# A change to a kernel

A Trainium2 kernel in raw Bass. Each change is traced through the code before it is run; then its result is given, and at the end why.

## The inputs

From the reference program:

~~~python
D_MODEL = 1024
BATCH = 1
SEQ = 256
DEPTH = 1
D_MIX = 2 * D_MODEL
EPS = 1e-6
NEG_INF = -1e30
ATT_WIDTH = D_MIX // 4
ATT_HEAD_DIM = 64
ATT_HEADS = ATT_WIDTH // ATT_HEAD_DIM
MOBA_BLOCK = 256
MOBA_TOPK = 3
MOBA_Q_CHUNK = 32
SSM_WIDTH = D_MIX // 2
SSM_HEAD_DIM = 64
SSM_HEADS = SSM_WIDTH // SSM_HEAD_DIM
SSM_GROUPS = 2
SSM_STATE = 128
SSM_CONV = 4
SSM_CHUNK = 128
SSM_CONV_DIM = SSM_WIDTH + 2 * SSM_GROUPS * SSM_STATE
MLSTM_WIDTH = D_MIX // 4
MLSTM_HEAD_DIM = 128
MLSTM_HEADS = MLSTM_WIDTH // MLSTM_HEAD_DIM
MLSTM_CONV = 4
MLSTM_CHUNK = 128
FFN_HIDDEN = 11 * D_MODEL // 4
FFN_CONV = 3
PROJ_SIZES = (ATT_WIDTH, ATT_WIDTH, ATT_WIDTH,
              SSM_WIDTH, SSM_CONV_DIM, SSM_HEADS,
              2 * MLSTM_WIDTH, MLSTM_WIDTH, MLSTM_WIDTH,
              MLSTM_HEADS, MLSTM_HEADS)
P_IN = sum(PROJ_SIZES)
kernel_name = "hybrid_moba_ssd_mlstm_convglu"
~~~

The reference program's inputs, by name, type and shape:

~~~text
x: float32 [1, 256, 1024]
norm1_w: float32 [1, 1024]
w_in: float32 [1, 1024, 6168]
q_norm_w: float32 [1, 64]
k_norm_w: float32 [1, 64]
ssm_conv_w: float32 [1, 4, 1536]
ssm_conv_b: float32 [1, 1536]
ssm_dt_bias: float32 [1, 16]
ssm_a_log: float32 [1, 16]
ssm_d: float32 [1, 16]
ssm_norm_w: float32 [1, 1024]
mlstm_conv_w: float32 [1, 4, 1024]
mlstm_conv_b: float32 [1, 1024]
mlstm_i_bias: float32 [1, 4]
mlstm_f_bias: float32 [1, 4]
mlstm_norm_w: float32 [1, 512]
w_out: float32 [1, 2048, 1024]
norm2_w: float32 [1, 1024]
ffn_w_up: float32 [1, 1024, 5632]
ffn_conv_w: float32 [1, 3, 2816]
ffn_conv_b: float32 [1, 2816]
ffn_w_down: float32 [1, 2816, 1024]
~~~

## The kernel

This version passes the check below. Parts that the changes do not touch are left out, as marked.

~~~python
from contextlib import ExitStack
import concourse.bass as bass
from concourse import mybir
F32 = mybir.dt.float32
F32R = mybir.dt.float32r
ACT = mybir.ActivationFunctionType
ALU = mybir.AluOpType
AX = mybir.AxisListType
P = 128
EPS = 1e-6
NEG = -1e30
def columns(D, SH):
    AW, SW = D // 2, D
    MW = D // 2
# ... lines 15 to 21 left out
    GC = 512
# ... lines 23 to 25 left out
def build(nc, A, out):
    _, T, D = A["x"].shape
    NT = T // P
    KD = D // P
    AW, DH = D // 2, 64
    AH = AW // DH
    SW = D
    SH, NG = SW // 64, 2
    MW = D // 2
    MH = MW // P
    FH = A["w_down"].shape[0] * 2
    FC = FH // P
    FJ = FC // 2
    GC = 512
# ... lines 40 to 42 left out
    assert (T, D, SH, AH, MH) == (256, 1024, 16, 8, 4) and FC % 2 == 0 and FJ % 2 == 1
    GROUPS, _, _ = columns(D, SH)
# ... lines 45 to 49 left out
    NR = 3
    with ExitStack() as ctx:
# ... lines 52 to 55 left out
        x_sb = sb("x_sb", [P, NT, D])
        wraw = sb("wraw", [P, NR, 2048])
        whi = sb("whi", [P, NR, 2048], F32R)
        wlo = sb("wlo", [P, NR, 2048], F32R)
        hT_hi = sb("hT_hi", [P, KD, T], F32R)
        hT_lo = sb("hT_lo", [P, KD, T], F32R)
        mixT_hi = sb("mixT_hi", [P, 8, T], F32R)
        mixT_lo = sb("mixT_lo", [P, 8, T], F32R)
        xn = sb("xn", [P, NT, D])
# ... lines 65 to 88 left out
        w24 = seg_b[:, 2 * P:2 * P + KD * 68].rearrange("p (k n) -> p k n", k=KD)
# ... lines 90 to 105 left out
        w24hi, w24lo = (m[:, :, :].rearrange("p c t -> p (c t)")[:, 0:KD * 68].rearrange("p (k n) -> p k n", k=KD)
# ... lines 107 to 115 left out
        gT_hi = mixT_hi[:, 0:4, :].rearrange("p (a i) t -> p a i t", a=2)
        gT_lo = mixT_lo[:, 0:4, :].rearrange("p (a i) t -> p a i t", a=2)
        pj = [ctx.enter_context(nc.psum_tensor(f"pj{i}", [P, 1024], F32)) for i in range(2)]
        mx = [ctx.enter_context(nc.psum_tensor(f"mx{i}", [P, 1024], F32)) for i in range(2)]
        bank = [mx[0][:, 0:512], mx[0][:, 512:1024], mx[1][:, 0:512], mx[1][:, 512:1024]]
        four = mx[1][:, :].rearrange("p (b x) -> p b x", b=2)[:, :, 0:2 * VA] \
            .rearrange("p b (h e) -> p b h e", e=VA)[:, :, :, 0:P + 1]
        def four_of(ap):
            return ap.rearrange("p (b h) e -> p b h e", b=2)[:, :, :, 0:P + 1]
        C_DT, C_LD, C_DTE, C_EL = (0, 16), (32, 48), 64, 80
        C_G, C_ENM, C_WI = (96, 100), (104, 108), 112
        p_n1, p_n2, p_scw, p_scb, p_mcw, p_mcb, p_mn, p_sn = 0, 8, 16, 64, 76, 108, 116, 120
        p_fcw, p_fcb, p_qn = P, P + 3 * FC, P + 4 * FC
        p_b3 = p_qn + 2
# ... lines 130 to 136 stand in the diff
            seg_exp seg_masked mt_ready y_ps y_added
            kt_ps ktok_ready sc_ps sw_ready cst_ps cst_copied num0_ps nu_part int1_ps int1_done num1_ps
            h_ready mnorm_sq mnorm_ssq mnorm_rt ml_rows mlT_ps mlT_hi mlT_lo
            qk_sq qk_ms qk_rt qk_rows qkT_ps qk_normed s_ps p_masked p_exp p_scaled pT_ps pT_copied o_ps att_hi att_lo
            yg_ready yg_ssq yg_ms yg_rt ssm_rows ssmT_ps ssmT_hi ssmT_lo
            x2_ps x2_ready ssq2 ms2 rt2 x2_rows h2_ps h2_hi h2_lo
            gbase gtap gconv gact gprod ghi glo last_ps res_ready out_done""".split()
        s = type("Signals", (), {name: sem(name) for name in names})
        wdma = [s.wdma0, s.wdma1, s.wdma2]
        w0_in = [s.w0_in0, s.w0_in1, s.w0_in2, s.w0_in3]
        ld_rows = nc.dram_tensor("ld_rows", [1, SH * T], F32)
        m_rows_d = nc.dram_tensor("m_rows_d", [1, MH * T], F32)
        block = ctx.enter_context(nc.Block())
        def in_unit(u):
            return A["w_in"][u * P:(u + 1) * P, :]
        def out_unit(i):
            return A["w_out"][i * P:(i + 1) * P, :]
        def up_unit(j, half):
            return A["w_up"][bass.ds(j * (2 * P) + half * P, P), :]
        def down_unit(j):
            return A["w_down"][bass.ds(j * P, P), :]
        def step_unit(i, c):
            return i * 3 + (U_FFN + 2 + c)
        def step_slot(c):
            return (U_FFN + 2 + c) % NR
        def landed(u):
            return 16 * (u // NR + (1 if u % NR else 0))
        def step_landed(i, c):
            return i * 16 + landed(U_FFN + 2 + c)
        def up_count(i):
            return U_FFN + 2 if isinstance(i, int) and i == 0 else i * 3 + (U_FFN + 1)
        def ffn_steps(eng, step):
            step(0, 0, first=True)
            with eng.Fori(0, (FJ - 3) // 2) as m:
                step(m * 2 + 1, 1)
# ... lines 172 to 179 stand in the diff
                eng.wait_ge(s.lo_done, u - 1 - sum(v < u for v in POOL_UNITS))
            else:
                eng.wait_ge(s.lo_done, u + (-1 - len(POOL_UNITS)))
        def hi_count(u):
            return u - 1 if isinstance(u, int) else u + -1
        @block.sync
        def _(sp):
            def slot_free(u):
                if not isinstance(u, int) or u >= NR:
                    lo_ready(sp, u - NR)
            def keep_rows():
                sp.wait_ge(s.rows_mx, 1)
                sp.dma_start(ld_rows.ap().rearrange("o (r t) -> (o r) t", t=T), ld[:, :]).then_inc(s.rows_kept, 16)
                sp.dma_start(m_rows_d.ap().rearrange("o (r t) -> (o r) t", t=T), mrow[:, :]).then_inc(s.rows_kept, 16)
            def spread_m():
                sp.wait_ge(s.rows_kept, 32)
                sp.dma_start(Wm_b[:, 0:1024], m_rows_d.ap().to_broadcast([P, MH * T])).then_inc(s.mb_spread, 16)
            def spread_ld(j):
                if j >= 2:
                    sp.wait_ge(s.y_ps, j - 1)
                sp.dma_start(seg_b[:, (j % 2) * 1024:(j % 2 + 1) * 1024],
                             ld_rows.ap()[:, j * 1024:(j + 1) * 1024].to_broadcast([P, 4 * T])).then_inc((s.ldb_even, s.ldb_odd)[j % 2], 16)
# ... lines 202 to 216 stand in the diff
                slot_free(U_OUT + i)
                sp.dma_start(wraw[:, (U_OUT + i) % NR, :], out_unit(i)).then_inc(wdma[(U_OUT + i) % NR], 16)
            def load_up(u, slot, j, half):
                slot_free(u)
                sp.dma_start(wraw[:, slot, :], up_unit(j, half)).then_inc(wdma[slot], 16)
            def load_down(u, slot, j):
                slot_free(u)
                sp.dma_start(wraw[:, slot, :], down_unit(j)).then_inc(wdma[slot], 16)
            for half in range(2):
                load_up(U_FFN + half, (U_FFN + half) % NR, 0, half)
            with sp.Fori(0, FJ - 1) as i:
                for half in range(2):
                    load_up(step_unit(i, half), step_slot(half), i + 1, half)
                load_down(step_unit(i, 2), step_slot(2), i)
            load_down(step_unit(FJ - 1, 0), step_slot(0), FJ - 1)
            sp.wait_ge(s.res_ready, 2)
            sp.dma_start(out[0, 0:P, :], x_sb[:, 0, :]).then_inc(s.out_done, 16)
            for half in range(2):
                cs = slice(half * 512, (half + 1) * 512)
                sp.wait_ge(s.res_ready, 3 + half)
                sp.dma_start(out[0, P:T, cs], x_sb[:, 1, cs]).then_inc(s.out_done, 16)
            sp.wait_ge(s.out_done, 16 * 3)
        NCONST = 9
        @block.gpsimd
        def _(pool):
            n = [0]
            def const(ins):
                n[0] += 1
                ins.then_inc(s.consts, 1)
                pool.wait_ge(s.consts, n[0])
            const(pool.memset(epsc[:, :], EPS))
            const(pool.memset(ident[:, :], 0.0))
            const(pool.affine_select(out=ident[:, :], in_=ident[:, :], compare_op=ALU.not_equal, fill=1.0, base=0,
                                     pattern=[[-1, P]], channel_multiplier=1))
            const(pool.memset(ones[:, :], 1.0))
            const(pool.memset(vaug[:, :, :, P:VA], 1.0))
            const(pool.memset(cmask[:, :], 0.0))
            const(pool.affine_select(out=cmask[:, 0:P], in_=cmask[:, 0:P], compare_op=ALU.is_ge, fill=NEG, base=0,
                                     pattern=[[-1, P]], channel_multiplier=1))
            const(pool.affine_select(out=cmask[:, P:384], in_=cmask[:, P:384], compare_op=ALU.is_ge, fill=NEG, base=P,
# ... lines 257 to 266 stand in the diff
                                        ALU.subtract).then_inc(s.lo_pool, 1)
            for u in POOL_UNITS:
                if u < 10:
                    split(u)
            pool.wait_ge(s.w_exp, MH * NT)
            wv = Wm_b[:, 0:1024].rearrange("p (a t) -> p a t", t=P)
            pool.affine_select(out=wv, in_=wv, compare_op=ALU.is_ge, fill=0.0, base=0,
                               pattern=[[0, MH * NT], [1, P]], channel_multiplier=-1).then_inc(s.w_sel, 1)
            for u in POOL_UNITS:
                if 10 <= u < 13:
                    split(u)
            for j in range(4):
                pool.wait_ge(s.seg_exp, 4 * NT * (j + 1))
                gv = seg_b[:, (j % 2) * 1024:(j % 2 + 1) * 1024].rearrange("p (a l) -> p a l", l=P)
# ... lines 281 to 286 left out
        def _(act):
            def split(u, slot=None, count=None):
                if slot is None:
                    slot, count = u % NR, landed(u)
                act.wait_ge(wdma[slot], count)
                if not isinstance(u, int) or u >= NR:
                    act.wait_ge(s.unit_done, u - NR + 1)
                nc.scalar.copy(whi[:, slot, :], wraw[:, slot, :]).then_inc(s.hi_done, 1)
            def row_norm(ready, ssq, ms, rt, col, between=None):
                for t in range(NT):
# ... lines 297 to 299 left out
                    nc.scalar.activation(junk, x_sb[:, t, :], ACT.Square,
# ... lines 301 to 304 left out
            def transposed_hi(ps_sem, hi_sem, dst, pcol, banks, only=None):
                for b in range(banks) if only is None else [only]:
                    act.wait_ge(ps_sem, b + 1)
# ... lines 308 to 313 left out
            def conv_params(g, b, i, tap):
                c = (g - 3 if g >= 3 else g) * 4 + 2 * b + i
                return (p_mcw + 8 * tap + c, p_mcb + c) if g >= 3 else (p_scw + 12 * tap + c, p_scb + c)
            def conv_base(g, b):
                group_computed(g)
                if g:
                    act.wait_ge(s.conv_act, 2 * g + b - 1)
                for i in range(2):
                    w, bias = conv_params(g, b, i, 3)
                    k = 2 * b + i
                    nc.scalar.activation(acc[:, b, i, :], pj[g % 2][:, k * T:(k + 1) * T], ACT.Identity,
                                         bias=par[:, bias:bias + 1], scale=par[:, w:w + 1]).then_inc(s.conv_base, 1)
            def conv_act(g, b):
                act.wait_ge(s.conv_done, 2 * g + b + 1)
# ... lines 328 to 333 stand in the diff
                act.wait_ge(s.rows_v, 1)
                nc.scalar.activation(r_l, r_v, ACT.Ln).then_inc(s.rows_l, 1)
            def rows_exps():
                act.wait_ge(s.rows_mx, 1)
                nc.scalar.activation(r_dec[:, 0:P], ld[:, 0:P], ACT.Exp, bias=ld[:, P - 1:P], scale=-1.0).then_inc(s.rows_ex, 1)
                nc.scalar.activation(r_dec[:, P:T], ld[:, P:T], ACT.Exp).then_inc(s.rows_ex, 1)
                nc.scalar.activation(r_enm, r_enm, ACT.Exp, scale=-1.0).then_inc(s.rows_ex, 1)
                nc.scalar.activation(r_wi[:, P:T], mrow[:, P:T], ACT.Exp, bias=mstart[:, 0:1], scale=-1.0).then_inc(s.rows_ex, 1)
            def w_exp():
                act.wait_ge(s.mb_spread, 16)
                act.wait_ge(s.cols_ready, 3)
                for h in range(MH):
                    for c in range(NT):
                        nc.scalar.activation(Wm[:, h, c, :], Wm[:, h, c, :], ACT.Exp, scale=-1.0,
                                             bias=cols[:, C_G[c] + h:C_G[c] + h + 1]).then_inc(s.w_exp, 1)
            def bc_copy():
                act.wait_ge(s.bc_ps, 2)
                nc.scalar.copy(cb_b[:, :], bank[0]).then_inc(s.bc_copied, 1)
                nc.scalar.copy(btok[:, :, :].rearrange("p g n -> p (g n)"), bank[1][:, 0:NG * P]).then_inc(s.bc_copied, 1)
            def st_copy():
                act.wait_ge(s.st_ps, 1)
                nc.scalar.copy(st_b[:, :], mx[1][:, :]).then_inc(s.st_copied, 1)
# ... lines 356 to 361 left out
            def mv_copy():
                group_computed(G_MV)
                nc.scalar.copy(vaug[:, :, :, 0:P],
                               pj[G_MV % 2][:, :].rearrange("p (c h d) -> p c h d", c=NT, h=MH)).then_inc(s.mv_ready, 1)
            def cst_copy():
                act.wait_ge(s.cst_ps, 1)
                nc.scalar.copy(four_of(Cst), four).then_inc(s.cst_copied, 1)
            def nu0_copy():
                act.wait_ge(s.num0_ps, 1)
                nc.scalar.copy(four_of(nu[:, 0, :, :]), four).then_inc(s.nu_part, 1)
# ... lines 372 to 382 left out
            def av_copy():
                group_computed(G_AV)
                nc.scalar.copy(v_att, pj[G_AV % 2][:, :].rearrange("p (c n) -> p c n", c=NT)).then_inc(s.av_ready, 1)
# ... lines 386 to 397 left out
            def pT_copy(h):
# ... lines 399 to 401 left out
                nc.scalar.copy(pT[:, h % 4, :], bank[2][:, 0:384]).then_inc(s.pT_copied, 1)
            def att_hi(r):
                act.wait_ge(s.o_ps, 2 * r + 2)
                nc.scalar.copy(mixT_hi[:, r, :], bank[3][:, 0:T]).then_inc(s.att_hi, 1)
# ... lines 406 to 409 left out
                act.wait_ge(s.mnorm_ssq, c + 1)
                nc.scalar.activation(stat[:, 8 + 4 * c:12 + 4 * c], stat[:, 8 + 4 * c:12 + 4 * c], ACT.Sqrt).then_inc(s.mnorm_rt, 1)
            def y_norm():
                for c in range(NT):
                    act.wait_ge(s.yg_ready, c + 1)
                    if c:
                        act.wait_ge(s.yg_ssq, NG * c)
                    for g in range(NG):
                        nc.scalar.activation(junk[:, g * GC:(g + 1) * GC], xn[:, c, g * GC:(g + 1) * GC], ACT.Square,
                                             accum_out=stat[:, 16 + 2 * c + g:17 + 2 * c + g]).then_inc(s.yg_ssq, 1)
                act.wait_ge(s.yg_ms, 1)
                nc.scalar.activation(stat[:, 20:24], stat[:, 20:24], ACT.Sqrt).then_inc(s.yg_rt, 1)
            jobs, first_jobs = {}, {}
            def at(slot, job, *args):
# ... lines 424 to 430 stand in the diff
            for g in range(NCONV):
                for b in range(2):
                    at(2 * g + 3, conv_act, g, b)
            at(3, rows_exps)
            at(7, w_exp)
            at(10, bc_copy)
            at(11, st_copy)
            at(12, mv_copy)
            for j in range(4):
                at((11, 12, 16, 17)[j], seg_exp, j)
            at(14, qk_square, G_AQ)
            at(15, qk_root, 0)
            at(16, qk_evac, 0)
            at(16, qk_square, G_AK)
# ... lines 445 to 468 left out
            first_at(24, z_evac, 1)
            first_at(24, att_hi, 1)
            first_at(25, att_hi, 2)
            first_at(26, att_hi, 3)
            at(24, transposed_hi, s.mlT_ps, s.mlT_hi, mixT_hi[:, 4:8, :], p_mn, 2)
            at(24, pT_copy, 6)
            at(24, pT_copy, 7)
            at(25, y_norm)
            at(27, transposed_hi, s.ssmT_ps, s.ssmT_hi, hT_hi, p_sn, 4)
            def piece_hi(u, k):
                if u == 0:
                    act.wait_ge(w0_in[k], 16)
                else:
# ... lines 482 to 493 stand in the diff
            nc.scalar.activation(junk, x_sb[:, 0, :], ACT.Square, accum_out=stat[:, 0:1]).then_inc(s.ssq1_0, 1)
            for t in range(NT):
                act.wait_ge((s.ssq1_0, s.ssq1_1)[t], 1)
                nc.scalar.activation(stat[:, 2 + t:3 + t], stat[:, t:t + 1], ACT.Sqrt, bias=epsc[:, 0:1], scale=1.0 / D).then_inc(s.rt1, 1)
            piece_hi(0, 0)
            act.wait_ge(s.par_in, 16)
            piece_hi(0, 1)
            for b in range(4):
                transposed_hi(s.hT_ps, s.hi_T, hT_hi, p_n1, 4, b)
                if b < 2:
                    piece_hi(0, 2 + b)
                if b == 2:
                    piece_hi(1, 0)
# ... lines 507 to 528 left out
            def gate_hi(i, b):
                act.wait_ge(s.gprod, i + 1)
                nc.scalar.copy(gT_hi[:, b, :, :], glu).then_inc(s.ghi, 1)
# ... lines 532 to 548 left out
        def _(dve):
# ... lines 550 to 560 left out
            def split(u, slot=None):
                if isinstance(u, int) and u in POOL_UNITS:
                    return
                if slot is None:
                    slot = u % NR
                dve.wait_ge(s.hi_done, hi_count(u))
                nc.vector.tensor_tensor(wlo[:, slot, :], wraw[:, slot, :], whi[:, slot, :].bitcast(F32),
                                        ALU.subtract).then_inc(s.lo_done, 1)
            def row_norm(ssq, ms, rt, rows, col, before=None):
                for t in range(NT):
# ... lines 571 to 574 left out
                    nc.vector.tensor_scalar(r, stat[:, col + t:col + t + 1], 1.0 / D, EPS, ALU.mult, ALU.add).then_inc(ms, 1)
                    dve.wait_ge(rt, t + 1)
                    link(nc.vector.reciprocal(r, r))
                    nc.vector.tensor_scalar(xn[:, t, :], x_sb[:, t, :], r, None, ALU.mult).then_inc(rows, 1)
            def transposed_lo(hi_sem, lo_sem, dst_hi, dst_lo, pcol, banks, only=None):
                for b in range(banks) if only is None else [only]:
                    dve.wait_ge(hi_sem, 2 * b + 2)
                    for i in range(2):
                        c = 2 * b + i
                        nc.vector.scalar_tensor_tensor(out=dst_lo[:, c, :], in0=bank[b][:, i * T:(i + 1) * T],
                                                       scalar=par[:, pcol + c:pcol + c + 1], in1=dst_hi[:, c, :].bitcast(F32),
                                                       op0=ALU.mult, op1=ALU.subtract).then_inc(lo_sem, 1)
            def rows_softplus():
                dve.wait_ge(s.small_ps, 1)
                mark(nc.vector.tensor_scalar(r_u[:, 0, :], bank[0][0:16, 0:T], bias3[0:16, 0:1], None, ALU.add))
                link(nc.vector.tensor_scalar(r_u[:, 1, :], bank[0][32:48, 0:T], -1.0, None, ALU.mult))
                mark(nc.vector.tensor_scalar(r_u[0:4, 1, :], r_u[0:4, 1, :], bias3[0:4, 1:2], None, ALU.subtract))
                link(nc.vector.tensor_scalar(r_li, bank[0][64:68, 0:T], bias3[64:68, 2:3], None, ALU.add))
                nc.vector.scalar_tensor_tensor(out=r_e, in0=r_u, scalar=-1.0, in1=r_u, op0=ALU.mult, op1=ALU.max).then_inc(s.rows_abs, 1)
# ... lines 594 to 596 left out
                link(nc.vector.scalar_tensor_tensor(out=r_e, in0=r_v, scalar=1.0, in1=r_e, op0=ALU.subtract, op1=ALU.subtract))
                dve.wait_ge(s.rows_l, 1)
                link(nc.vector.tensor_tensor(r_l, r_l, r_e, ALU.subtract))
                link(nc.vector.scalar_tensor_tensor(out=r_u, in0=r_u, scalar=0.0, in1=r_l, op0=ALU.max, op1=ALU.add))
            def rows_scans():
                dve.wait_ge(s.expa_r, 1)
                link(nc.vector.tensor_scalar(r_dta, r_u[:, 0, :], expa[:, 0:1], -1.0, ALU.mult, ALU.mult))
                for c in range(NT):
                    q = slice(c * P, (c + 1) * P)
                    mark(nc.vector.tensor_tensor_scan(ld[:, q], ones[:, :], r_dta[:, q], 0.0, ALU.mult, ALU.add))
                    mark(nc.vector.tensor_tensor_scan(r_cumf[:, q], ones[0:4, :], r_u[0:4, 1, q], 0.0, ALU.mult, ALU.subtract))
                settled()
                link(nc.vector.tensor_tensor(r_g, r_li, r_cumf, ALU.subtract))
                link(nc.vector.tensor_tensor_scan(mrow[:, 0:P], ones[0:4, :], r_g[:, 0:P], 0.0, ALU.mult, ALU.max))
                link(nc.vector.tensor_tensor(mstart[:, :], r_cumf[:, P - 1:P], mrow[:, P - 1:P], ALU.add))
                link(nc.vector.tensor_tensor_scan(mrow[:, P:T], ones[0:4, :], r_g[:, P:T], mstart[:, 0:1], ALU.mult, ALU.max))
                nc.vector.tensor_tensor(r_enm, r_cumf, mrow[:, :], ALU.add).then_inc(s.rows_mx, 1)
            def rows_dec():
                dve.wait_ge(s.rows_ex, 4)
                nc.vector.tensor_tensor(r_dec[:, 0:P], r_dec[:, 0:P], r_u[:, 0, 0:P], ALU.mult).then_inc(s.rows_sc, 1)
            def cols_copy():
                dve.wait_ge(s.cols_ps, 1)
                nc.vector.tensor_scalar(cols[:, C_LD[0]:C_DTE], bank[0][:, C_LD[0]:C_DTE], -1.0, None, ALU.mult).then_inc(s.cols_ready, 1)
                nc.vector.tensor_copy(cols[:, 0:C_LD[0]], bank[0][:, 0:C_LD[0]]).then_inc(s.cols_ready, 1)
                nc.vector.tensor_copy(cols[:, C_DTE:116], bank[0][:, C_DTE:116]).then_inc(s.cols_ready, 1)
            def conv_taps(g, b):
                dve.wait_ge(s.conv_base, 4 * g + 2 * b + 2)
                for back in (1, 2, 3):
                    for i in range(2):
# ... lines 626 to 628 left out
                        ins = nc.vector.scalar_tensor_tensor(out=acc[:, b, i, back:T], in0=pj[g % 2][:, k * T:(k + 1) * T - back],
                                                             scalar=par[:, w:w + 1], in1=acc[:, b, i, back:T],
                                                             op0=ALU.mult, op1=ALU.add)
# ... lines 632 to 637 left out
            def xs_evac(c, half):
                dve.wait_ge(s.xs_ps, 2 * c + half + 1)
                ps = bank[2 * c + half].rearrange("p (h d) -> p h d", h=8)
                cs = slice(half * GC, (half + 1) * GC)
                def of(ap):
                    return ap.rearrange("p (h d) -> p h d", h=8)
                nc.vector.tensor_tensor(of(xn[:, c, cs]), ps, heads(Dbc[:, 8 * half:8 * half + 8], 64), ALU.mult)
                if c == 0:
                    nc.vector.tensor_tensor(of(xw_b[:, cs]), ps, heads(cols[:, C_DTE + 8 * half:C_DTE + 8 * half + 8], 64), ALU.mult)
                d = C_DT[c] + 8 * half
                nc.vector.tensor_tensor(of(xdt[:, c, cs]), ps, heads(cols[:, d:d + 8], 64), ALU.mult).then_inc(s.xs_done, 1)
            def inter_evac():
                dve.wait_ge(s.inter_ps, 1)
                for g in range(NG):
                    cs = slice(g * GC, (g + 1) * GC)
                    mark(nc.vector.tensor_tensor(xw_b[:, cs].rearrange("p (h d) -> p h d", h=8),
                                                 bank[2 + g].rearrange("p (h d) -> p h d", h=8),
                                                 heads(cols[:, C_EL + 8 * g:C_EL + 8 * g + 8], 64), ALU.mult))
                settled()
                nc.vector.tensor_tensor(xn[:, 1, :], xn[:, 1, :], xw_b[:, 0:1024], ALU.add).then_inc(s.inter_done, 1)
            def mt(j):
                dve.wait_ge(s.seg_masked, j + 1)
                dve.wait_ge(s.bc_copied, 2)
                for c in range(NT):
                    cb = cbT[:, j // 2, c, :].unsqueeze(1).to_broadcast([P, 4, P])
                    nc.vector.tensor_tensor(seg[:, j % 2, c, :, :], seg[:, j % 2, c, :, :], cb, ALU.mult).then_inc(s.mt_ready, 1)
            def y_add(j):
# ... lines 665 to 667 left out
                yv = xn[:, :, 256 * j:256 * (j + 1)]
                nc.vector.tensor_tensor(yv, yv, bank[2].rearrange("p (c n) -> p c n", c=NT), ALU.add).then_inc(s.y_added, 1)
            def ktok_evac():
# ... lines 671 to 673 left out
                nc.vector.scalar_tensor_tensor(out=ktok, in0=bank[3].rearrange("p (h e) -> p h e", h=MH), scalar=SCALE_M,
                                               in1=w, op0=ALU.mult, op1=ALU.mult).then_inc(s.ktok_ready, 1)
            def sw_evac(c):
                dve.wait_ge(s.sc_ps, c + 1)
                nc.vector.scalar_tensor_tensor(out=sw[:, c, :, :], in0=bank[3].rearrange("p (h t) -> p h t", h=MH),
                                               scalar=SCALE_M, in1=Wm[:, :, c, :], op0=ALU.mult, op1=ALU.mult).then_inc(s.sw_ready, 1)
            def int1_evac():
                dve.wait_ge(s.int1_ps, 1)
                wi = cols[:, C_WI:C_WI + 4].rearrange("p (b h) -> p b h", b=2).unsqueeze(3).to_broadcast([P, 2, 2, P + 1])
                nc.vector.tensor_tensor(four_of(nu[:, 1, :, :]), four, wi, ALU.mult).then_inc(s.int1_done, 1)
# ... lines 684 to 688 left out
            def m_rows(c):
# ... lines 690 to 692 left out
                link(nc.vector.scalar_tensor_tensor(out=den, in0=raw, scalar=-1.0, in1=raw, op0=ALU.mult, op1=ALU.max))
# ... lines 694 to 696 left out
                nc.vector.tensor_tensor(nv, nv, heads(den, P), ALU.mult).then_inc(s.h_ready, 1)
            def m_ssq(c):
# ... lines 699 to 701 left out
                nc.vector.tensor_scalar(st, st, 1.0 / P, EPS, ALU.mult, ALU.add).then_inc(s.mnorm_ssq, 1)
            def m_gate(c):
# ... lines 704 to 708 left out
                link(nc.vector.tensor_tensor(nv, nv, heads(st, P), ALU.mult))
                nc.vector.tensor_tensor(nv, nv, so[:, c, :].rearrange("p (h d) -> p h d", h=MH), ALU.mult).then_inc(s.ml_rows, 1)
            def qk_ssq(i):
# ... lines 712 to 714 left out
                nc.vector.tensor_scalar(r, r, 1.0 / DH, EPS, ALU.mult, ALU.add).then_inc(s.qk_ms, 1)
            def qk_scale(i):
# ... lines 717 to 719 left out
                nc.vector.tensor_tensor(qk_rows[:, i, :].rearrange("p (a d) -> p a d", d=DH),
                                        pj[(G_AQ + i) % 2][:, :].rearrange("p (a d) -> p a d", d=DH), heads(r, DH),
                                        ALU.mult).then_inc(s.qk_rows, 1)
            def p_mask(h):
# ... lines 724 to 726 left out
                elif h == 2:
# ... lines 728 to 732 left out
                nc.vector.tensor_scalar(sums[:, h, 2:4], sums[:, h, 0:2], -SCALE_A, None, ALU.mult).then_inc(s.p_masked, 1)
            def p_scale(h):
                dve.wait_ge(s.p_exp, 2 * h + 2)
                link(nc.vector.reciprocal(sums[:, h, 6:8], sums[:, h, 4:6]))
                for t, (a, b) in enumerate(((0, P), (P, 384))):
                    p = pr[:, h % 5, a:b]
                    nc.vector.tensor_scalar(p, p, sums[:, h, 6 + t:7 + t], None, ALU.mult).then_inc(s.p_scaled, 1)
            def att_lo(r):
                dve.wait_ge(s.att_hi, r + 1)
                nc.vector.tensor_tensor(mixT_lo[:, r, :], bank[3][:, 0:T], mixT_hi[:, r, :].bitcast(F32),
                                        ALU.subtract).then_inc(s.att_lo, 1)
            def y_gate():
                dve.wait_ge(s.y_added, 4)
                dve.wait_ge(s.z_ready, 2)
                for c in range(NT):
                    nc.vector.tensor_tensor(xn[:, c, :], xn[:, c, :], sz[:, c, :], ALU.mult).then_inc(s.yg_ready, 1)
            def y_scale():
                dve.wait_ge(s.yg_ssq, NT * NG)
                nc.vector.tensor_scalar(stat[:, 20:24], stat[:, 16:20], 1.0 / GC, EPS, ALU.mult, ALU.add).then_inc(s.yg_ms, 1)
                dve.wait_ge(s.yg_rt, 1)
                link(nc.vector.reciprocal(stat[:, 20:24], stat[:, 20:24]))
                for c in range(NT):
                    for g in range(NG):
                        y = xn[:, c, g * GC:(g + 1) * GC]
                        nc.vector.tensor_scalar(y, y, stat[:, 20 + 2 * c + g:21 + 2 * c + g], None, ALU.mult).then_inc(s.ssm_rows, 1)
            jobs, first_jobs = {}, {}
            def at(slot, job, *args):
# ... lines 760 to 770 stand in the diff
            at(2, rows_scans)
            at(3, rows_dec)
            at(5, cols_copy)
            for c in range(NT):
                for half in range(2):
                    at(7 + 2 * c, xs_evac, c, half)
            at(12, inter_evac)
            for j in range(4):
                at((12, 14, 16, 18)[j], mt, j)
                at(14 + 2 * j, y_add, j)
            at(13, ktok_evac)
            at(14, sw_evac, 0)
            at(16, sw_evac, 1)
            for i in range(2):
# ... lines 785 to 810 left out
            at(24, y_gate)
            at(25, y_scale)
            at(27, transposed_lo, s.ssmT_hi, s.ssmT_lo, hT_hi, hT_lo, p_sn, 4)
            def piece_lo(k):
                cs = slice(k * 512, (k + 1) * 512)
                dve.wait_ge(s.w1_hi, k + 1)
                nc.vector.tensor_tensor(wlo[:, 1, cs], wraw[:, 1, cs], whi[:, 1, cs].bitcast(F32), ALU.subtract).then_inc(s.w1_lo, 1)
            dve.wait_ge(s.x_in1, 16)
            nc.vector.scalar_tensor_tensor(out=xn[:, 1, :], in0=x_sb[:, 1, :], scalar=1.0, in1=x_sb[:, 1, :], op0=ALU.mult,
                                           op1=ALU.mult, accum_out=stat[:, 1:2]).then_inc(s.ssq1_1, 1)
            dve.wait_ge(s.x_in0, 16)
            for t in range(NT):
                r = stat[:, 2 + t:3 + t]
                dve.wait_ge(s.rt1, t + 1)
# ... lines 825 to 831 stand in the diff
                if b == 2:
                    piece_lo(0)
                    piece_lo(1)
            piece_lo(2)
            piece_lo(3)
            for u in range(U_FFN - 1):
                for job, args in first_jobs.get(u, []):
                    job(*args)
                split(u + 2)
                for job, args in jobs.get(u, []):
                    job(*args)
            def add_mix(t):
                if t == 0:
                    dve.wait_ge(s.x2_ps, 1)
                else:
                    dve.wait_ge(s.unit_done, U_FFN)
                nc.vector.tensor_tensor(x_sb[:, t, :], x_sb[:, t, :], pj[t][:, :], ALU.add).then_inc(s.x2_ready, 1)
# ... lines 849 to 852 left out
            def gate_taps(i, b):
                dve.wait_ge(s.gbase, i * 2 + 2)
                for back in (1, 2):
                    if back == 2:
                        dve.wait_ge(s.gtap, i * 2 + 2)
                    for k in range(2):
                        ins = nc.vector.scalar_tensor_tensor(out=acc[:, 0, k, back:T], in0=pj[b][:, k * T:(k + 1) * T - back],
                                                             scalar=par[:, bass.ds(i * 2 + (p_fcw + FC * (2 - back) + k), 1)],
                                                             in1=acc[:, 0, k, back:T], op0=ALU.mult, op1=ALU.add)
                        if back == 1:
                            ins.then_inc(s.gtap, 1)
                        elif k == 1:
                            ins.then_inc(s.gconv, 1)
            def gate_mul(i, b):
                dve.wait_ge(s.gact, i + 1)
                nc.vector.tensor_tensor(glu, glu, pj[b][:, 512:1024].rearrange("p (i t) -> p i t", i=2),
                                        ALU.mult).then_inc(s.gprod, 1)
            def gate_lo(i, b):
                dve.wait_ge(s.ghi, i + 1)
                nc.vector.tensor_tensor(gT_lo[:, b, :, :], glu, gT_hi[:, b, :, :].bitcast(F32), ALU.subtract).then_inc(s.glo, 1)
# ... lines 873 to 887 left out
            gate_lo(FJ - 1, (FJ - 1) % 2)
            for k in range(2 * NT):
                dve.wait_ge(s.last_ps, k + 1)
                t, cs = k // 2, slice(k % 2 * 512, (k % 2 + 1) * 512)
                nc.vector.tensor_tensor(x_sb[:, t, cs], x_sb[:, t, cs], mx[t][:, cs], ALU.add).then_inc(s.res_ready, 1)
        @block.tensor
        def _(pe):
            def products(ps, a_hi, a_lo, b_hi, b_lo, start, stop, shared=False):
                pe_mm = nc.tensor.matmul
                pe_mm(ps, a_hi, b_hi, start=start, stop=False, skip_group_check=shared)
                pe_mm(ps, a_hi, b_lo, start=False, stop=False, skip_group_check=shared)
                return pe_mm(ps, a_lo, b_hi, start=False, stop=stop, skip_group_check=shared)
            def channels_first(ps, slot, half, turned=None, pieces=None):
                for k in range(4):
# ... lines 902 to 908 stand in the diff
                        ins = products(ps[:, c * T:(c + 1) * T], whi[:, slot, w], wlo[:, slot, w], hT_hi[:, kk, :], hT_lo[:, kk, :],
                                       kk == 0 and c % 2 == 0, kk == KD - 1, shared=True)
                return ins
            def tokens_first(ps, slot, half):
                for k in range(4):
                    kk = half * 4 + k
                    w = slice(k * 512, (k + 1) * 512)
                    for t in range(NT):
                        q = slice(t * P, (t + 1) * P)
                        ins = products(ps[:, t * 512:(t + 1) * 512], hT_hi[:, kk, q], hT_lo[:, kk, q],
                                       whi[:, slot, w], wlo[:, slot, w], kk == 0, kk == KD - 1)
                return ins
            def rows_times_pair(dst, a_hi, a_lo, slot, first, last, ready=None, z_read=False):
                for k in range(2):
                    if ready:
                        ready(k)
                    for t in range(NT):
                        if z_read and k == 0:
                            pe.wait_ge(s.z_ready, t + 1)
                        q = slice(t * P, (t + 1) * P)
                        for half in range(2):
                            w = slice(k * 1024 + half * 512, k * 1024 + (half + 1) * 512)
                            ins = products(dst[t][:, half * 512:(half + 1) * 512], a_hi[k][:, q], a_lo[k][:, q],
                                           whi[:, slot, w], wlo[:, slot, w], first and k == 0, last and k == 1)
                return ins
            def transpose(dst, src, k=P):
# ... lines 935 to 950 stand in the diff
            def cols_turn():
                pe.wait_ge(s.rows_sc, 1)
                pe.wait_ge(s.rows_ex, 4)
                lo, hi = slice(0, P), slice(P, T)
                for col, src in ((C_DT[0], r_u[:, 0, lo]), (C_DT[1], r_u[:, 0, hi]), (C_LD[0], ld[:, lo]), (C_LD[1], ld[:, hi]),
                                 (C_DTE, r_dec[:, lo]), (C_EL, r_dec[:, hi])):
                    transpose(bank[0][:, col:col + 16], src, 16)
                for col, src in ((C_G[0], r_g[:, lo]), (C_G[1], r_g[:, hi]), (C_ENM[0], r_enm[:, lo]), (C_ENM[1], r_enm[:, hi]),
                                 (C_WI, r_wi[:, hi])):
                    ins = transpose(bank[0][:, col:col + 4], src, 4)
                ins.then_inc(s.cols_ps, 1)
            def xs_turn():
                pe.wait_ge(s.conv_act, 4)
                pe.wait_ge(s.cols_ready, 3)
# ... lines 965 to 969 left out
            def bc():
                pe.wait_ge(s.conv_act, 6)
                pe.wait_ge(s.xs_done, 2)
                for g in range(NG):
                    for c in range(NT):
                        q = slice(c * P, (c + 1) * P)
# ... lines 976 to 1011 left out
            def scores(c):
# ... lines 1013 to 1016 left out
                q = slice(c * P, (c + 1) * P)
# ... lines 1018 to 1049 left out
            def s_out(h):
# ... lines 1051 to 1053 left out
                hp = slice(64 * (h % 2), 64 * (h % 2) + 64)
# ... lines 1055 to 1073 left out
                mm(o[:, P:T], v_att[:, 1, 64 * h:64 * h + 64], pT[:, h % 4, T:384], False, True).then_inc(s.o_ps, 1)
            def ml_turn():
                pe.wait_ge(s.ml_rows, NT)
                pe.wait_ge(s.p_masked, AH)
                for b in range(2):
                    for i in range(2):
                        for c in range(NT):
                            ins = transpose(bank[b][:, i * T + c * P:i * T + (c + 1) * P], nu[:, c, 2 * b + i, 0:P])
                    ins.then_inc(s.mlT_ps, 1)
            def ssm_turn():
                pe.wait_ge(s.ssm_rows, NT * NG)
                pe.wait_ge(s.mlT_lo, MH)
                pe.wait_ge(s.att_lo, 4)
                turn_rows(s.ssm_rows, s.ssmT_ps)
# ... lines 1088 to 1094 stand in the diff
            at(10, state)
            at(11, inter)
            for j in range(4):
                at(13 + 2 * j, y_out, j)
            at(12, kt)
            at(13, scores, 0)
            at(14, cst)
            at(15, scores, 1)
            at(16, num0)
            at(18, int1)
            at(20, num1)
            at(15, qk_turn, 0)
            at(17, qk_turn, 1)
            for r in range(2):
                at(18 + r, s_out, 2 * r)
                at(18 + r, s_out, 2 * r + 1)
            for r in range(5):
                if r < 4:
                    at(21 + r, pT_out, 2 * r)
                if r == 0:
                    at(21, s_out, 4)
                    at(21, s_out, 5)
                if r > 0:
                    at(21 + r, o_out, 2 * r - 2)
                    at(21 + r, o_out, 2 * r - 1)
                if r < 4:
                    at(21 + r, pT_out, 2 * r + 1)
                if r == 1:
                    at(22, s_out, 6)
                    at(22, s_out, 7)
# ... lines 1125 to 1131 stand in the diff
                g, half = divmod(u, 2)
                if half == 0 and g >= 2:
                    pe.wait_ge(*read_by[g - 2])
                if u >= 2:
                    lo_ready(pe, u)
                kind = channels_first if g < NCONV else tokens_first
                if g == 0:
                    channels_first(pj[0], u, half, s.lo_T, (s.w0_lo, s.w1_lo)[u]).then_inc(s.unit_done, 1)
                else:
                    kind(pj[g % 2], u % NR, half).then_inc(s.unit_done, 1)
                for job, args in jobs.get(u, []):
                    job(*args)
            def mix(kc):
                if 4 <= kc < 12:
# ... lines 1146 to 1148 left out
            def mix_ready(kc):
                if kc < 4:
                    pe.wait_ge(s.att_lo, kc + 1)
                elif kc < 12:
# ... lines 1153 to 1163 left out
            for t in range(NT):
                for i in (-2, -1):
# ... lines 1166 to 1169 left out
                    for k in range(2):
                        a_hi, a_lo = mix(kc + k)
                        for half in range(2):
                            w = slice(k * 1024 + half * 512, k * 1024 + (half + 1) * 512)
                            ins = products(pj[t][:, half * 512:(half + 1) * 512], a_hi[:, t * P:(t + 1) * P], a_lo[:, t * P:(t + 1) * P],
                                           whi[:, u % NR, w], wlo[:, u % NR, w], False, i == -1 and k == 1)
                    if i == -1 and t == 0:
                        ins.then_inc(s.x2_ps, 1)
                    elif t == 1:
                        ins.then_inc(s.unit_done, 1)
            turn_rows(s.x2_rows, s.h2_ps)
# ... lines 1181 to 1200 left out
            for t in range(NT):
                q = slice(t * P, (t + 1) * P)
                for half in range(2):
                    for k in range(2):
                        w = slice(k * 1024 + half * 512, k * 1024 + (half + 1) * 512)
                        ins = products(mx[t][:, half * 512:(half + 1) * 512], gT_hi[:, b, k, q], gT_lo[:, b, k, q],
                                       whi[:, slot, w], wlo[:, slot, w], False, k == 1)
                    ins.then_inc(s.last_ps, 1)
def laid_out(inputs):
    import numpy as np
    x = np.ascontiguousarray(inputs["x"])
    D = x.shape[2]
    KD = D // P
    SH = inputs["ssm_d"].shape[1]
    groups, o_dt, o_if = columns(D, SH)
# ... lines 1216 to 1224 left out
    w24 = np.zeros((P, KD, 68), np.float32)
    for c, n, o in ((0, SH, o_dt), (32, 4, o_if + 4), (64, 4, o_if)):
        w24[:, :, c:c + n] = w_in[:, o:o + n].reshape(KD, P, n).transpose(1, 0, 2)
# ... lines 1228 to 1243 left out
    return {
        "x": x,
        "w_in": np.concatenate([rows_to_lines(w_in[:, o:o + 512], 4) for o in groups]),
        "w24": w24.reshape(P, KD * 68),
# ... lines 1248 to 1268 left out
~~~

## The check

Each version is built for the chip and then run in the instruction-level simulator with its race detector on. The run must end, and the outputs must be finite and agree with the reference within bounds. A version can fail by a data race, a semaphore race, a deadlock, NaN or inf, wrong values, a read of memory that it has not written, or a refusal by the build. The simulator fills memory that was never written with NaN and refuses most reads of bytes that still belong to an earlier tile.

## Change 1, to the kernel above

~~~diff
--- before.py
+++ after.py
@@ -130,7 +130,7 @@
         p_D = p_b3 + 4
         bias3, Dbc = par[:, p_b3:p_b3 + 4], par[:, p_D:p_D + SH]
         names = """x_in0 x_in1 par_in w24_in consts wdma0 wdma1 wdma2 hi_done lo_done lo_pool unit_done
-            w0_in0 w0_in1 w0_in2 w0_in3 w0_hi w0_lo w1_hi w1_lo ssq1_0 ssq1_1 rt1 xn_rows hT_ps hi_T lo_T w24_hi w24_lo small_ps
+            w0_in0 w0_in1 w0_in2 w0_in3 w0_hi w0_lo0 w0_lo w1_hi w1_lo ssq1_0 ssq1_1 rt1 xn_rows hT_ps hi_T lo_T w24_hi w24_lo small_ps
             rows_abs rows_e rows_v rows_l expa_r rows_mx rows_kept mb_spread ldb_even ldb_odd rows_ex rows_sc cols_ps cols_ready
             w_exp w_sel vec conv_base conv_done conv_act mv_ready mo_ready av_ready z_ready
             xs_ps xs_done bc_ps bc_copied st_ps st_copied inter_ps inter_done
@@ -172,8 +172,11 @@
                 step(m * 2 + 2, 0)
             step(FJ - 2, (FJ - 2) % 2, last=True)
         def lo_ready(eng, u):
-            if isinstance(u, int) and u < 2:
-                eng.wait_ge((s.w0_lo, s.w1_lo)[u], 4)
+            if isinstance(u, int) and u == 0:
+                eng.wait_ge(s.w0_lo0, 1)
+                eng.wait_ge(s.w0_lo, 3)
+            elif isinstance(u, int) and u == 1:
+                eng.wait_ge(s.w1_lo, 4)
             elif isinstance(u, int) and u in POOL_UNITS:
                 eng.wait_ge(s.lo_pool, POOL_UNITS.index(u) + 1)
             elif isinstance(u, int):
@@ -202,15 +205,15 @@
             rows_jobs = {8: [(keep_rows, ())], 9: [(spread_m, ())], 10: [(spread_ld, (0,)), (spread_ld, (1,))],
                          18: [(spread_ld, (2,))], 20: [(spread_ld, (3,))]}
             sp.dma_start(x_sb[:, 0, :], A["x"][0, 0:P, :]).then_inc(s.x_in0, 16)
+            sp.dma_start(x_sb[:, 1, :], A["x"][0, P:T, :]).then_inc(s.x_in1, 16)
             for k in range(4):
                 sp.dma_start(wraw[:, 0, k * 512:(k + 1) * 512], in_unit(0)[:, k * 512:(k + 1) * 512]).then_inc(w0_in[k], 16)
                 if k == 0:
                     sp.dma_start(par[:, :], A["par"][:, :]).then_inc(s.par_in, 16)
+            sp.dma_start(w24, A["w24"].rearrange("p (k n) -> p k n", k=KD)).then_inc(s.w24_in, 16)
             for u in range(1, U_OUT):
                 slot_free(u)
                 sp.dma_start(wraw[:, u % NR, :], in_unit(u)).then_inc(wdma[u % NR], 16)
-                if u == 1:
-                    sp.dma_start(w24, A["w24"].rearrange("p (k n) -> p k n", k=KD)).then_inc(s.w24_in, 16)
                 for job, args in rows_jobs.get(u, []):
                     job(*args)
             for i in range(len(OUT_PAIRS)):
@@ -257,10 +260,15 @@
                                      pattern=[[-1, T]], channel_multiplier=1))
             const(pool.memset(mrow[:, :], 0.0))
             assert n[0] == NCONST
-            for k in range(4):
+            pool.wait_ge(s.xn_rows, 3)
+            for k in range(1, 4):
                 cs = slice(k * 512, (k + 1) * 512)
                 pool.wait_ge(s.w0_hi, k + 1)
                 nc.gpsimd.tensor_tensor(wlo[:, 0, cs], wraw[:, 0, cs], whi[:, 0, cs].bitcast(F32), ALU.subtract).then_inc(s.w0_lo, 1)
+            pool.wait_ge(s.w24_in, 16)
+            pool.tensor_copy(w24hi, w24).then_inc(s.w24_hi, 1)
+            pool.wait_ge(s.w24_hi, 1)
+            nc.gpsimd.tensor_tensor(w24lo, w24, w24hi.bitcast(F32), ALU.subtract).then_inc(s.w24_lo, 1)
             def split(u):
                 pool.wait_ge(s.hi_done, hi_count(u))
                 nc.gpsimd.tensor_tensor(wlo[:, u % NR, :], wraw[:, u % NR, :], whi[:, u % NR, :].bitcast(F32),
@@ -328,6 +336,7 @@
                 c = (g - 3 if g >= 3 else g) * 4 + 2 * b
                 nc.scalar.activation((mqkT if g >= 3 else xbcT)[:, c:c + 2, :], acc[:, b, :, :], ACT.Silu).then_inc(s.conv_act, 1)
             def rows_softplus():
+                nc.scalar.preload_act_table_set("natural_log_exp_and_others")
                 act.wait_ge(s.rows_abs, 1)
                 nc.scalar.activation(r_e, r_e, ACT.Exp, scale=-1.0).then_inc(s.rows_e, 1)
                 nc.scalar.activation(expa[:, :], bias3[0:16, 3:4], ACT.Exp).then_inc(s.expa_r, 1)
@@ -424,7 +433,7 @@
                 jobs.setdefault(slot, []).append((job, args))
             def first_at(slot, job, *args):
                 first_jobs.setdefault(slot, []).append((job, args))
-            at(1, rows_softplus)
+            at(0, rows_softplus)
             for g in range(NCONV):
                 for b in range(2):
                     at(2 * g + 2, conv_base, g, b)
@@ -482,12 +491,6 @@
                     act.wait_ge(s.wdma1, 16)
                 cs = slice(k * 512, (k + 1) * 512)
                 nc.scalar.copy(whi[:, u, cs], wraw[:, u, cs]).then_inc((s.w0_hi, s.w1_hi)[u], 1)
-            def w24_split():
-                act.wait_ge(s.w24_in, 16)
-                act.wait_ge(s.consts, NCONST)
-                nc.scalar.copy(w24hi, w24).then_inc(s.w24_hi, 1)
-            at(0, w24_split)
-            act.dma_start(x_sb[:, 1, :], A["x"][0, P:T, :]).then_inc(s.x_in1, 16)
             nc.scalar.preload_act_table(ACT.Sqrt)
             act.wait_ge(s.consts, 1)
             act.wait_ge(s.x_in0, 16)
@@ -760,11 +763,7 @@
                 jobs.setdefault(slot, []).append((job, args))
             def first_at(slot, job, *args):
                 first_jobs.setdefault(slot, []).append((job, args))
-            def w24_split():
-                dve.wait_ge(s.w24_hi, 1)
-                nc.vector.tensor_tensor(w24lo, w24, w24hi.bitcast(F32), ALU.subtract).then_inc(s.w24_lo, 1)
-            at(0, w24_split)
-            at(1, rows_softplus)
+            at(0, rows_softplus)
             for g in range(NCONV):
                 for b in range(2):
                     at(2 * g + 2, conv_taps, g, b)
@@ -825,7 +824,10 @@
                 if t == 1:
                     dve.wait_ge(s.ssq1_1, 1)
                 link(nc.vector.reciprocal(r, r))
-                nc.vector.tensor_scalar(xn[:, t, :], x_sb[:, t, :], r, None, ALU.mult).then_inc(s.xn_rows, 1)
+                for cs in ((slice(0, D),), (slice(0, D // 2), slice(D // 2, D)))[t]:
+                    nc.vector.tensor_scalar(xn[:, t, cs], x_sb[:, t, cs], r, None, ALU.mult).then_inc(s.xn_rows, 1)
+            dve.wait_ge(s.w0_hi, 1)
+            nc.vector.tensor_tensor(wlo[:, 0, 0:512], wraw[:, 0, 0:512], whi[:, 0, 0:512].bitcast(F32), ALU.subtract).then_inc(s.w0_lo0, 1)
             dve.wait_ge(s.par_in, 16)
             for b in range(4):
                 transposed_lo(s.hi_T, s.lo_T, hT_hi, hT_lo, p_n1, 4, b)
@@ -902,7 +904,11 @@
                     kk = half * 4 + k
                     if turned:
                         pe.wait_ge(turned, kk + 1)
-                    if pieces:
+                    if pieces is s.w0_lo and k == 0:
+                        pe.wait_ge(s.w0_lo0, 1)
+                    elif pieces is s.w0_lo:
+                        pe.wait_ge(s.w0_lo, k)
+                    elif pieces:
                         pe.wait_ge(pieces, k + 1)
                     for c in range(4):
                         w = slice(k * 512 + c * P, k * 512 + (c + 1) * P)
@@ -935,16 +941,19 @@
                 return nc.tensor.transpose(dst, src, ident[0:k, 0:k])
             def mm(dst, a, b, start=True, stop=True):
                 return nc.tensor.matmul(dst, a, b, start=start, stop=stop)
-            def turn_rows(rows_sem, ps_sem):
+            def turn_rows(rows_sem, ps_sem, halves=False):
                 for t in range(NT):
                     pe.wait_ge(rows_sem, t + 1)
                     for c in range(KD):
+                        if halves and t == NT - 1 and c == KD // 2:
+                            pe.wait_ge(rows_sem, t + 2)
                         ins = transpose(bank[c // 2][:, (c % 2) * T + t * P:(c % 2) * T + (t + 1) * P], xn[:, t, c * P:(c + 1) * P])
                         if t == NT - 1 and c % 2:
                             ins.then_inc(ps_sem, 1)
             def small_proj():
                 pe.wait_ge(s.w24_lo, 1)
                 for k in range(KD):
+                    pe.wait_ge(s.lo_T, k + 1)
                     ins = products(bank[0][0:68, 0:T], w24hi[:, k, :], w24lo[:, k, :],
                                    hT_hi[:, k, :], hT_lo[:, k, :], k == 0, k == KD - 1)
                 ins.then_inc(s.small_ps, 1)
@@ -1088,7 +1097,7 @@
             jobs = {}
             def at(slot, job, *args):
                 jobs.setdefault(slot, []).append((job, args))
-            at(1, small_proj)
+            at(0, small_proj)
             at(4, cols_turn)
             at(6, xs_turn)
             at(9, bc)
@@ -1125,7 +1134,7 @@
             at(23, ml_turn)
             at(26, ssm_turn)
             pe.wait_ge(s.consts, 3)
-            turn_rows(s.xn_rows, s.hT_ps)
+            turn_rows(s.xn_rows, s.hT_ps, True)
             read_by = [(s.conv_done, 2 * g + 2) for g in range(NCONV)] + [
                 (s.mv_ready, 1), (s.qk_rows, 1), (s.qk_rows, 2), (s.mo_ready, 1), (s.av_ready, 1)]
             for u in range(U_OUT):
~~~

### Trace

**Step 1, the hunks.**
- Names: adds semaphore `w0_lo0`.
- `lo_ready`: unit 0 needs `w0_lo0` 1 and `w0_lo` 3; unit 1 still needs `w1_lo` 4.
- SP: takes over the load of `x_sb[:, 1, :]` (`x_in1`); the `w24` load moves ahead of `in_unit(1)`.
- Pool: waits `xn_rows` 3, splits pieces 1 to 3 of `wlo[:, 0]`, then makes `w24hi` and `w24lo`.
- ACT: `preload_act_table_set` added; `rows_softplus` moves from slot 1 to slot 0; `w24_split` (with its wait on `consts` NCONST) and the `x_in1` DMA go.
- DVE: `w24_split` goes, `rows_softplus` moves to slot 0; row 1 of `xn` is scaled in two halves; piece 0 of `wlo[:, 0]` is split here.
- PE: per-piece waits, `halves` in `turn_rows`, per-k `lo_T` waits in `small_proj`, which moves from slot 1 to slot 0.

**Step 2, the pieces of unit 0.** Does every count match?
- DVE adds 1 to `w0_lo0` after `dve.wait_ge(s.w0_hi, 1)`.
- Pool runs k = 1, 2, 3, waiting `w0_hi` 2, 3, 4, and takes `w0_lo` to 1, 2, 3.
- PE at k = 0 waits `w0_lo0` 1; at k = 1, 2, 3 it waits `w0_lo` 1, 2, 3.

Each wait meets exactly the piece that it reads. For unit 1, `pieces` is `s.w1_lo`, both new branches are false, and `pe.wait_ge(pieces, k + 1)` remains. Each semaphore has a single incrementing engine. No count is off.

**Step 3, reuse of slot 0.** SP's `slot_free(3)` calls `lo_ready(sp, 0)`, which waits `w0_lo0` 1 and `w0_lo` 3. All four readers of `wraw[:, 0, :]` pieces on DVE and Pool are then complete, and each had waited on ACT's copy. ACT's `split(3)` waits `wdma0` at `landed(3)` = 16 and `unit_done` 1, so `whi` slot 0 is overwritten only after PE finished unit 0. Those PE reads waited for every `wlo` write, so a later split into `wlo` slot 0 follows through `hi_done`.

**Step 4, the halves of `xn`.** DVE scales t = 0 whole (`xn_rows` 1), then columns 0:512 of t = 1 (2), then 512:1024 (3). PE waits 1 for t = 0, 2 at the start of t = 1, and 3 at `c == KD // 2` = 4, whose source starts at column 512. VectorE's queue is strict FIFO as the Trainium skill's TensorE page states, and the increments ride on the producers, so 2 covers the first half. The square that used `xn[:, 1, :]` as scratch is fenced by `dve.wait_ge(s.ssq1_1, 1)`. The other two calls of `turn_rows` leave `halves` False. The reads are covered.

**Step 5, startup waits: can they form a circle?**
- DVE's new wait on `w0_hi` 1 needs ACT's `piece_hi(0, 0)`, which follows both `rt1` increments and `w0_in0`.
- Those need `ssq1_0` from ACT and `ssq1_1` from DVE, the latter issued first on DVE after `x_in1`, now loaded by SP with no wait before it.
- Pool's `xn_rows` 3 needs DVE, and through `rt1` ACT. Its constants come earlier, so PE's `consts` 3 is not held behind it.
- `w0_hi` 4 needs `piece_hi(0, 3)`, after `transposed_hi` for b = 1, which needs `hT_ps` 2 from `turn_rows`. PE reaches that without any split weight.

The chain ends at the DMAs.

**Step 6, `small_proj` at slot 0.** PE does unit 0, then waits `w24_lo` 1 and `lo_T` 1 to 8. Pool's `w24_lo` needs `w24_in` and its own pieces. `lo_T` 8 needs DVE's b = 3, before DVE's slot loop. DVE's slot 0 then takes `split(2)`, if 2 is not a Pool unit, and `small_ps`. ACT's loop head is left out; its printed `rows_softplus` waits `rows_abs`, which DVE raises after `small_ps`. PE needs nothing from DVE's slot jobs to raise `small_ps`. No cycle appears in the printed lines.

**Step 7, bank 0.** `bank[0]` held the transposes of chunks 0 and 1. Does `small_proj` overwrite them too early? In unit 0 PE already waited `turned` up to `kk + 1` = 4, so `lo_T` 2 is passed and DVE's reads of bank 0 are done; DVE had waited `hi_T` 2, so ACT's are too. DVE may still read banks 2 and 3 (`mx[1]`), which are other banks. The start flag at k = 0 clears bits only in bank 0, as the PSUM page states, so the group open in `pj[0]` between units 0 and 1 keeps its bits. The next writer of bank 0, `cols_turn`, waits `rows_sc`. That closes the collision question.

**Step 8, the removed `consts` NCONST wait.** It ordered ACT, and DVE through `w24_hi`, behind `ones`, `mrow`, `cmask` and `vaug`. What replaces it? Every `const` makes Pool wait for its own completion, and Pool raises `w24_lo` after all nine. PE waits `w24_lo`, raises `small_ps`; DVE waits `small_ps`, raises `rows_abs`; ACT waits `rows_abs`. So DVE's scans with `ones` and writes of `mrow` come after the memsets, and ACT after slot 0 as well. The earlier uses keep their own waits: `epsc` behind `act.wait_ge(s.consts, 1)`, `ident` behind `pe.wait_ge(s.consts, 3)`. Order is kept transitively.

**Step 9, `w24` and its split.** The load goes to `seg_b` columns 256 to 799. The old position had no SP wait before it either (`slot_free(1)` waits for nothing), so moving it ahead loses no ordering. `spread_ld` overwrites `seg_b` only after `rows_kept`, which follows `rows_mx` and therefore `small_ps` and Pool's reads.

Pool's second instruction reads what the first wrote. The GPSIMD page warns that consecutive Pool instructions are no barrier between cores; here `pool.wait_ge(s.w24_hi, 1)` stands between them, and each stays on its own partitions. Both operands are SBUF, so no PSUM rule is touched; Pool already writes an F32R tile with `tensor_tensor`. The definition of the tiles behind `w24hi` is partly left out, so their aliases cannot be fully shown; the printed reader is `small_proj`, behind `w24_lo`.

**Step 10, earlier row writes.** `rows_softplus` writes `r_u`, `r_li` and `r_e`, whose places are left out. After `small_ps` and DVE's own `piece_lo(3)`, the startup work on x, `xn` and the squares is finished; what the printed lines leave overlapping is weight splitting and PE's unit 1. No conflict is visible. DVE's slot 2 taps come later as before.

**Step 11, the table preload.** `natural_log_exp_and_others` holds both Exp and Ln, as the ScalarE page says, and those are the functions that follow. Whether the builder offers `preload_act_table_set` is not shown by the printed lines; `preload_act_table` is used. This is a small residual risk, not a finding.

**Step 12, weighing.** No count, order or bank fault was found. The riskiest new access is the DVE and ACT use of Pool's constants without the NCONST wait; `pe.wait_ge(s.w24_lo, 1)` followed by `small_ps` closes it. Next is `small_proj` writing bank 0 early, closed by `pe.wait_ge(turned, kk + 1)` in unit 0. The expectation is a pass, with the hidden aliases and the preload call as the remaining doubt.

Verdict before the run: it passes the check (chance of passing: 87 in 100).

### Result

The version passed the check.

## Why change 1 passed

A near version failed with a data race:

~~~text
RaceCondition: Single-core race (core 0)
READ(hT_hi) without proper synchronization with prior op WRITE(hT_hi) which is Activation instruction #12, but this READ is only synchronized with Activation instructions through #11.
Prior Instruction I-269 : ACT Activation wait:S[hT_ps]>=3 out=[dt.float32r@hT_hi_set+1024:[[2048, 128], [1, 256]]] in=[dt.float32@mx1_set:[[1024, 128], [1, 256]], 0, dt.float32@par_set+4:[[238, 128], [1, 1]], 0] func=ActivationFunctionType.Copy  update:S[hi_T]++1
[cut]
~~~

From that version to this one:

~~~diff
--- before.py
+++ after.py
@@ -954,4 +954,5 @@
                 pe.wait_ge(s.w24_lo, 1)
                 for k in range(KD):
+                    pe.wait_ge(s.lo_T, k + 1)
                     ins = products(bank[0][0:68, 0:T], w24hi[:, k, :], w24lo[:, k, :],
                                    hT_hi[:, k, :], hT_lo[:, k, :], k == 0, k == KD - 1)
~~~

The move that could most easily have broken is `small_proj` going from `at(1, small_proj)` to `at(0, small_proj)`. Slot 0 runs straight after PE's unit 0, and `channels_first` with half 0 waits `turned` only up to `kk + 1` = 4. `small_proj` reads `hT_hi[:, k, :]` and `hT_lo[:, k, :]` for k = 0 to 7. At slot 1, unit 1 had already waited `lo_T` up to 8; at slot 0 nothing earlier on PE covers chunks 4 to 7. The line `pe.wait_ge(s.lo_T, k + 1)` inside the loop does.

The near version lacks exactly that line. Its message names a READ of `hT_hi` against the ACT write with `wait:S[hT_ps]>=3` at `hT_hi_set+1024`. With T = 256 that offset is chunk 4, the first chunk past unit 0's waits; it says the reader is synchronized only through Activation #11, one short of #12. The reader is not printed in the cut message; likely it is the k = 4 product of `small_proj`. `lo_T` covers the ACT write too, since `transposed_lo` waits `hi_sem` at `2 * b + 2` before it raises `lo_T`. The deciding rule comes from the code and the message: PE must itself wait, directly or through a chain, on the writer of each chunk.

The trace in hindsight. Right outcome, but the place that decides is barely touched: step 6 lists `lo_T` 1 to 8 only to look for a cycle, and step 7 checks bank 0. No step asks who orders the reads of chunks 4 to 7 of `hT_hi` and `hT_lo`, and step 12 ranks the constants and bank 0 as riskiest instead. Steps 6, 9 and 10 rested partly on left-out lines (ACT's loop head, the aliases of `w24hi`, the places of the row buffers); step 11 left `preload_act_table_set` open. The pass settles these for the build and the simulator, not for the chip.

To carry over. When a job is moved to an earlier slot, list every chunk it reads and recount which waits on that engine now come before it; where only a wait of the skipped unit covered one of those chunks, that wait must reappear, directly or through a chain, before the read.
